# A change to a kernel

A Trainium2 kernel in Tile. Each change is traced through the code before it is run; then its result is given, and at the end why.

## The inputs

From the reference program:

~~~python
D_MODEL = 1024
BATCH = 1
SEQ = 256
DEPTH = 1
ATTN_HEADS = 8
HEAD_DIM = 64
ATTN_WIDTH = ATTN_HEADS * HEAD_DIM
Q_BLOCK = 128
POOL_WINDOWS = (2, 4, 8, 16)
POOL_GROUPS = len(POOL_WINDOWS)
POOL_WIDTH = D_MODEL - ATTN_WIDTH
POOL_GROUP_DIM = POOL_WIDTH // POOL_GROUPS
IN_WIDTH = 3 * ATTN_WIDTH + ATTN_HEADS + POOL_WIDTH
N_EXPERT_GROUPS = 4
EXPERTS_PER_GROUP = 8
TOP_K_EXPERT = 2
D_EXPERT = 256
N_MOD = 6
EPS = 1e-6
NEG_INF = -1e30
FGATE_BIAS_INIT = 3.0
CHUNK = 64
SB_HEADS = 8
SB_HEAD_DIM = 64
SB_WIDTH = SB_HEADS * SB_HEAD_DIM
HG_HEADS = 4
HG_HEAD_DIM = 128
HG_WIDTH = HG_HEADS * HG_HEAD_DIM
N_BRANCH = 2
D_FF = 4 * D_MODEL
IN_COLS = 3 * SB_WIDTH + 4 * HG_WIDTH + N_BRANCH * D_MODEL
_drawn_inputs = setup_inputs
def setup_inputs(seed=0):
    out = dict(first_inputs(seed))
    for name, value in second_inputs(seed + 1).items():
        if name != "x":
            out[name + "_2"] = value
    return out
def setup_inputs(seed=0):
    import zlib
    import numpy as np
    out = dict(_drawn_inputs(seed))
    spreads = {}
    factors = {'norm_mix_g': 6.121,
     'norm_ffn_g': 4.22,
     'b_fgate': 47.405,
     'b_router_group': 8.0,
     'b_router_expert': 8.0,
     'b_gate_2': 6.14,
     'lb_logits_2': 3.237,
     'hg_norm_g_2': 3.585}
    for name, (base, spread) in spreads.items():
        noise = np.random.default_rng([zlib.crc32(name.encode()), seed]).standard_normal(out[name].shape)
        drawn = base * np.exp(spread * noise) if base else spread * noise
        out[name] = __import__('jax').numpy.asarray(drawn.astype(out[name].dtype))
    for name, factor in factors.items():
        out[name] = (out[name] * factor).astype(out[name].dtype)
    return out
~~~

## The kernel

This version passes the check below. Parts that the changes do not touch are left out, as marked.

~~~python
from contextlib import ExitStack
from itertools import chain
import numpy as np
import concourse.bass as bass
import concourse.tile as tile
from concourse import mybir
from concourse.bass import ds
F32 = mybir.dt.float32
F32R = mybir.dt.float32r
BF = mybir.dt.bfloat16
I32 = mybir.dt.int32
AF = mybir.ActivationFunctionType
OP = mybir.AluOpType
AX = mybir.AxisListType
PSUM = bass.MemoryType.PSUM
EPS = 1e-6
C_IO, C_TG, C_TE, C_SEL, C_PRC, C_N = 0, 32, 36, 44, 52, 116
V_C, V_GM, V_GF, V_G1, V_G2, V_BG, V_PS, V_HG, V_LB, V_BF, V_BR, V_BA, V_N = 0, 8, 16, 24, 32, 40, 56, 60, 64, 72, 73, 109, 157
def nb(tag):
    return {"f3": 3, "t5": 5}.get(tag, 4)
class Stream:
    def __init__(self, nc, look):
        self.nc, self.look = nc, look
        self.srcs, self.raw, self.n_load = [], {}, 0
        self.whole, self.halves, self.parts, self.slots = [], [], [], {}
        self.split_pool, self.pool_lo, self.held, self.late = None, False, 0, None
# ... lines 27 to 29 left out
        if split:
            self.halves += [(i, 0), (i, 1)]
        else:
            self.whole.append(i)
    def load_to(self, n):
        while self.n_load < min(n, len(self.srcs)):
            src, slot = self.srcs[self.n_load]
            pool, tag = self.slots[slot]
            t = pool.tile([128, 2048], F32, name=f"w{slot}", tag=tag)
            self.nc.sync.dma_start(t, src)
            self.raw[self.n_load] = t
            self.n_load += 1
    def next(self):
        i = self.whole.pop(0)
        self.load_to(i + 1)
        return self.raw.pop(i)
    def split_to(self, n):
        nc = self.nc
        while len(self.parts) + self.held < n and self.halves:
            i, h = self.halves.pop(0)
            self.load_to(i + 1)
            w = self.raw[i][:, 1024 * h:1024 * h + 1024]
            if h:
                del self.raw[i]
            hi = self.split_pool.tile([128, 1024], F32R, name="whi")
            lo = self.split_pool.tile([128, 1024], F32R, name="wlo")
            nc.scalar.activation(hi, w, AF.Copy)
            low = lambda e, lo=lo, w=w, hi=hi: e.tensor_tensor(lo, w, hi.bitcast(F32), op=OP.subtract)
            if self.late is not None:
                self.late.append(low)
            else:
                low(nc.gpsimd if self.pool_lo else nc.vector)
            self.parts.append((hi, lo))
    def flush(self):
        for f in self.late:
            f(self.nc.vector)
        self.late = None
    def unsplit(self):
        i = self.halves.pop(0)[0]
        self.halves.pop(0)
        self.load_to(i + 1)
        return self.raw.pop(i)
    def next2(self, ahead=True):
        self.split_to(1 + self.held)
        t = self.parts.pop(0)
        if ahead:
            self.split_to(self.look)
        return t
def merge(*chains):
    chains = list(chains)
    while chains:
        for c in list(chains):
            try:
                next(c)
            except StopIteration:
                chains.remove(c)
def tile_kernel(tc, a, out):
    nc = tc.nc
    ctx = ExitStack()
    with ctx:
        ctx.enter_context(tc.manual_schedule())
        body(tc, nc, ctx, a, out)
LOOK, LOOK3 = 2, 3
SOME = (1, 1, 1, 1, 1, 3, 2, 2)
ND = 256
def body(tc, nc, ctx, a, out):
    ring = ctx.enter_context(tc.tile_pool(name="ring", bufs=1))
    hp_ = ctx.enter_context(tc.tile_pool(name="hp", bufs=1))
    cp = ctx.enter_context(tc.tile_pool(name="cp", bufs=1))
    def pad(pool, n):
        pool.tile([128, n // 4], F32, name="pad", bufs=1)
    pad(hp_, 288)
    V, S, G = nc.vector, nc.scalar, nc.gpsimd
    mm = nc.tensor.matmul
    def mmx(out_, l, r, start, stop):
        if len(l) == 1:
            mm(out_, l[0], r[0], start=start, stop=stop)
        else:
            mm(out_, l[0], r[0], start=start, stop=False)
            mm(out_, l[0], r[1], start=False, stop=False)
# ... lines 110 to 116 stand in the diff
    cst = cp.tile([128, C_N], F32, name="cst")
    nc.sync.dma_start(cst, a["cst"])
    jp = cp.tile([128, 128], I32, name="jp")
    G.iota(jp, pattern=[[1, 128]], base=0, channel_multiplier=-1)
    ident = cp.tile([128, 128], F32, name="ident")
    V.tensor_scalar(ident, jp, 0, None, op0=OP.is_equal)
    lt = cp.tile([128, 128], F32, name="lt")
    V.tensor_scalar(lt, jp, 0, None, op0=OP.is_gt)
    S.preload_act_table_set("natural_log_exp_and_others")
    p1 = ExitStack()
    ctx.callback(p1.close)
    ring2 = p1.enter_context(tc.tile_pool(name="ring2", bufs=1))
    p1a = ExitStack()
    ctx.callback(p1a.close)
    wp = p1a.enter_context(tc.tile_pool(name="wp", bufs=LOOK + 1))
    q1 = p1a.enter_context(tc.tile_pool(name="q1", bufs=1))
    ps = p1a.enter_context(tc.tile_pool(name="ps", bufs=1, space=PSUM))
    pad(wp, 32)
    wf = q1.tile([128, 8, 8], F32, name="wf")
    nc.sync.dma_start(wf, a["w_f"])
    wpl = q1.tile([128, 4, 128], F32, name="wpl")
    wr = cp.tile([128, 8, 36], F32, name="wr")
# ... lines 139 to 145 stand in the diff
        lo, _, hi = x.partition("-")
        return range(int(lo), int(hi or lo) + 1)
    plan = plan.split()
    for what, where in zip(plan[::2], plan[1::2]):
        w, split = src[what[0]]
        for i, slot in zip(span(what[1:]), span(where)):
            st.add(w[i], split, slot)
    ones = cp.tile([128, 1], F32, name="ones")
    V.memset(ones, 1.0)
    identb = q1.tile([128, 128], BF, name="identb")
    V.tensor_copy(identb, ident)
    cmb = q1.tile([128, 128], BF, name="cmb")
    V.tensor_scalar(cmb, lt, -1e30, None, op0=OP.mult)
    selb = q1.tile([128, 8], BF, name="selb")
    V.tensor_copy(selb, cst[:, C_SEL:C_SEL + 8])
    ltb = cp.tile([128, 128], BF, name="ltb")
    V.tensor_copy(ltb, lt)
    ones32 = q1.tile([128, 32], F32, name="ones32")
    V.memset(ones32, 1.0)
    onesb = cp.tile([128, 128], BF, name="onesb")
    V.memset(onesb, 1.0)
    cT = vec[:, V_C:V_C + 8]
    ce = q1.tile([128, 8], F32, name="ce")
    S.activation(ce, cT, AF.Exp, scale=-1.0)
    V.tensor_scalar(ce, ce, 1.0, None, op0=OP.add)
    V.reciprocal(ce, ce)
    cs = q1.tile([128, 8, 32], F32, name="cs")
    G.memset(cs, 0.0)
    V.tensor_tensor(cs[:, :, 0], cT, ce, op=OP.mult)
    lbl = vec[:, V_LB:V_LB + 8].rearrange("p (r h) -> p r h", r=2)
    lb = cp.tile([128, 4], F32, name="lb")
    olb = cp.tile([128, 4], F32, name="olb")
    le_ = q1.tile([128, 2, 4], F32, name="le_")
    V.tensor_tensor(lb, lbl[:, 0], lbl[:, 1], op=OP.max)
    V.tensor_tensor(le_, lbl, lb[:, None, :].to_broadcast([128, 2, 4]), op=OP.subtract)
    S.activation(le_, le_, AF.Exp)
    V.tensor_tensor(lb, le_[:, 0], le_[:, 1], op=OP.add)
    V.reciprocal(lb, lb)
    V.tensor_tensor(lb, lb, le_[:, 0], op=OP.mult)
    V.tensor_scalar(olb, lb, -1.0, 1.0, op0=OP.mult, op1=OP.add)
    def nat():
        S.preload_act_table_set("natural_log_exp_and_others")
    def inv_sqrt(dst, v, pool, n):
        w = pool.tile([128, n], F32, name="isw", bufs=2)
        u = pool.tile([128, n], F32, name="isu", bufs=2)
        S.activation(w, v, AF.Ln)
        S.activation(w, w, AF.Exp, scale=-0.5)
        V.scalar_tensor_tensor(u, v, -0.5, w, op0=OP.mult, op1=OP.mult)
        V.tensor_tensor(u, u, w, op=OP.mult)
        V.scalar_tensor_tensor(dst, u, 1.5, w, op0=OP.add, op1=OP.mult)
    def rms_scale(dst, src, pool, sq):
        ss = pool.tile([128, 2], F32, name="ss")
        for t in range(2):
            S.activation(sq[:, t], src[:, t], AF.Square, scale=1.0 / 32.0, accum_out=ss[:, t:t + 1])
        V.tensor_scalar(ss, ss, EPS, None, op0=OP.add)
        inv_sqrt(dst, ss, pool, 2)
    def scale_rows(dst, src, r, t):
        if t == 0:
            V.tensor_scalar(dst[:, t], src[:, t], r[:, t:t + 1], None, op0=OP.mult)
        else:
            S.activation(dst[:, t], src[:, t], AF.Copy, scale=r[:, t:t + 1])
    xn = cp.tile([128, 2, 1024], F32, name="xn")
    r1 = q1.tile([128, 2], F32, name="r1")
    rms_scale(r1, xt, q1, xn)
    for t in range(2):
        scale_rows(xn, xt, r1, t)
    def transposed(ps, tag, src):
        r = []
        for c2 in range(4):
            pt = ps.tile([128, 2, 256], F32, name="ptr", tag=tag, bufs=nb(tag))
            for c in range(2):
                for t in range(2):
                    d = 2 * c2 + c
                    nc.tensor.transpose(pt[:, c, 128 * t:128 * t + 128], src[:, t, 128 * d:128 * d + 128], ident)
            r += [pt[:, 0], pt[:, 1]]
        return r
    xT = transposed(ps, "a", xn)
    modT = cp.tile([128, 6, 8], F32, name="modT")
    def ada_first():
        last = None
        for d in range(9):
            if d < 8:
# ... lines 228 to 233 left out
                S.activation(mr, pa[:, 0:256], AF.Copy)
            if last:
# ... lines 236 to 238 left out
                V.tensor_tensor(modT[:, 0:2, d - 1], pl[:, 256:258], vec[:, V_BA + d - 1:V_BA + 16:8], op=OP.add)
                yield
            last = pa, mr
    def ada_next(g):
# ... lines 243 to 257 left out
        S.activation(mr, p, AF.Copy)
        yield
        p = ps.tile([128, 4, 128], F32, name="pa", tag="m", bufs=2)
        for b in range(4):
            nc.tensor.transpose(p[:, b], mr[:, 128 * b:128 * b + 128], ident)
        V.tensor_tensor(modT[:, 2 * g:2 * g + 2].rearrange("p m (d b) -> p b (m d)", b=4), p[:, :, 0:128:32],
                        vec[:, V_BA + 16 * g:V_BA + 16 * g + 16].rearrange("p (j b) -> p b j", b=4), op=OP.add)
# ... lines 265 to 270 left out
    V.tensor_tensor(wfl, wf, wfh.bitcast(F32), op=OP.subtract)
    def evac_split(pool, src, hi, lo, scale=1.0, bias=None, v=0):
        t = pool.tile([128, 256], F32, name="evt", bufs=3)
        if v:
            if bias is None:
                S.activation(t, src, AF.Copy, scale=scale)
# ... lines 277 to 280 left out
        else:
# ... lines 282 to 285 left out
            S.activation(hi, t, AF.Copy)
            G.tensor_tensor(lo, t, hi.bitcast(F32), op=OP.subtract)
    A1 = q1.tile([128, 8], F32, name="A1")
    hT = hp_.tile([128, 8, 256], F32R, name="hT", tag="hT")
    hL = hp_.tile([128, 8, 256], F32R, name="hL", tag="hL")
    for d, _ in enumerate(ada_first()):
        V.scalar_tensor_tensor(A1[:, d:d + 1], mod(1)[:, d:d + 1], 1.0, vec[:, V_GM + d:V_GM + d + 1], op0=OP.add, op1=OP.mult)
        evac_split(q1, xT[d], hT[:, d], hL[:, d], A1[:, d:d + 1], mod(0)[:, d:d + 1], v=d % 2)
# ... lines 294 to 304 left out
    for k in range(8):
        mmx(pf[0:8], (wfh[:, k], wfl[:, k]), (hT[:, k], hL[:, k]), start=(k == 0), stop=(k == 7))
    fz = q1.tile([8, 256], F32, name="fz", tag="mr", bufs=2)
    S.activation(fz, pf[0:8], AF.Identity, bias=vec[0:8, V_BF:V_BF + 1])
    fa = q1.tile([8, 256], F32, name="fa", tag="mr", bufs=2)
    S.activation(fa, fz, AF.Abs)
    S.activation(fa, fa, AF.Exp, scale=-1.0)
    S.activation(fa, fa, AF.Ln, bias=ones[0:8])
    V.scalar_tensor_tensor(fz, fz, 0.0, fa, op0=OP.min, op1=OP.subtract)
    fF = q1.tile([8, 256], F32, name="fF")
    V.tensor_tensor_scan(fF, ones[0:8].to_broadcast([8, 256]), fz, 0.0, op0=OP.mult, op1=OP.add)
# ... lines 316 to 319 left out
    def feat(w, dst, scale=1.0):
        p = ps.tile([128, 256], F32, name="pp", tag="a", bufs=4)
        for k in range(8):
            mmx(p, sub(w, slice(None), slice(128 * k, 128 * k + 128)), (hT[:, k], hL[:, k]), start=(k == 0), stop=(k == 7))
        S.activation(dst, p, AF.Copy, scale=scale)
# ... lines 325 to 331 left out
    for i in range(2):
        pv = [ps.tile([128, 256], F32, name="pv", tag="a", bufs=4) for t in range(2)]
        for kh in range(2):
            w = st.next2()
            for k in range(4 * kh, 4 * kh + 4):
                for t in range(2):
                    mmx(pv[t], (hT[:, k, 128 * t:128 * t + 128], hL[:, k, 128 * t:128 * t + 128]),
                        sub(w, slice(None), slice(256 * (k % 4), 256 * (k % 4) + 256)), start=(k == 0), stop=(k == 7))
            some(i + kh < 2)
        for t in range(2):
            S.activation(vt[:, t, 256 * i:256 * i + 256], pv[t], AF.Copy)
# ... lines 343 to 357 left out
    def pool_out(g):
# ... lines 359 to 361 left out
        evac_split(q1, p, catH[:, i], catL[:, i], vec[:, V_PS + g:V_PS + g + 1])
# ... lines 363 to 369 left out
    def scores(hp):
# ... lines 371 to 378 left out
        for h in pair:
            for t in range(2):
                mm(sc[h][:, SL[t]], selb[0:96, h:h + 1].to_broadcast([96, 128]), F3[0:96, 0:128 * (t + 1)], start=False, stop=False)
# ... lines 382 to 402 left out
    def turned(hp):
        for h in (2 * hp, 2 * hp + 1):
            p_ = prob.pop(h)
            pt = ps.tile([128, 384], F32, name="pT", tag="a", bufs=4)
            nc.tensor.transpose(pt[:, 0:128], p_[:, 256:384], ident)
            nc.tensor.transpose(pt[:, 128:256], p_[:, 0:128], ident)
            nc.tensor.transpose(pt[:, 256:384], p_[:, 128:256], ident)
            PT[h] = PTs[h % 2]
            if h % 2:
                V.tensor_copy(PT[h], pt)
            else:
                S.activation(PT[h], pt, AF.Copy)
# ... lines 415 to 443 left out
    def rows_of(ps, tag, m, dst):
        pgs = []
        for h in range(2):
            p = ps.tile([128, 4, 128], F32, name="pgb", tag=tag, bufs=4)
            for c in range(4):
                nc.tensor.transpose(p[:, c], mod(m)[:, 4 * h + c:4 * h + c + 1].to_broadcast([128, 128]), ident)
            pgs.append(p)
        yield
        for h, p in enumerate(pgs):
            S.activation(dst[:, 512 * h:512 * h + 512], p.rearrange("p c d -> p (c d)"), AF.Copy)
        yield
    ss2 = cp.tile([128, 2, 2], F32, name="ss2")
    def residual(acc, gain, dst, h, t, pool, ss):
        c = slice(512 * h, 512 * h + 512)
        m = pool.tile([128, 512], F32, name="rm", tag=("vt", "kT")[t])
        if gain is not None:
            V.tensor_tensor(m, acc, gain[:, c], op=OP.mult)
# ... lines 461 to 464 left out
    def row_product(ps, tag, actT, n_k, st, hook=None, last=0):
# ... lines 466 to 491 left out
    A2 = cp.tile([128, 8], F32, name="A2")
    SH2 = mod(3)
    def token_block(pool, ps, tag, h2T, t):
        for b in range(2):
            pt = ps.tile([128, 4, 128], F32, name="pn", tag=tag, bufs=4)
            for c in range(4):
                d = 4 * b + c
                nc.tensor.transpose(pt[:, c], xn[:, t, 128 * d:128 * d + 128], ident)
            for c in range(4):
                d = 4 * b + c
                o = h2T[:, d, 128 * t:128 * t + 128]
                if b:
                    S.activation(o, pt[:, c], AF.Identity, scale=A2[:, d:d + 1], bias=SH2[:, d:d + 1])
                else:
                    V.tensor_scalar(o, pt[:, c], A2[:, d:d + 1], SH2[:, d:d + 1], op0=OP.mult, op1=OP.add)
    xT = []
    def turned1(t, h):
        pt = ps.tile([128, 4, 128], F32, name="pn", tag="a", bufs=4)
        for c in range(4):
            d = 4 * h + c
            nc.tensor.transpose(pt[:, c], xt[:, t, 128 * d:128 * d + 128], ident)
        o = xT[0][:, 4 * h:4 * h + 4, 128 * t:128 * t + 128]
        if t:
            S.activation(o, pt, AF.Copy)
        else:
            V.tensor_copy(o, pt)
    gbf = cp.tile([128, 1024], F32, name="gbf", tag="gbf")
    br = q1.tile([128, 36], F32, name="br")
    pb = ps.tile([128, 36], F32, name="pb", tag="s", bufs=2)
    pl = ps.tile([128, 2, 36], F32, name="pl", tag="s", bufs=2)
    def logits(t, ks):
        for k in ks:
            mm(pl[:, t], xT[0][:, k, 128 * t:128 * t + 128], wr[:, k], start=(k == 0), stop=(k == 7))
    units = iter(range(4))
    gb = []
    def between():
        n = next(units)
        if n == 0:
            pool_end(0)
            turned(3)
        elif n == 1:
            pool_out(0)
            values(3)
            gb.append(q1.tile([128, 1040], F32, name="gb", tag="scr2")[:, 0:1024])
            list(rows_of(ps, "a", 2, gb[0]))
        some(1)
    acc = row_product(ps, "a", (catH, catL), 8, st, between)
    for t in range(2):
        residual(acc[t], gb[0], xt, 0, t, q1, ss2)()
    step = []
    def after(acc=None):
        n = len(step)
        step.append(n)
        if n == 0:
            V.scalar_tensor_tensor(A2, mod(4), 1.0, vec[:, V_GF:V_GF + 8], op0=OP.add, op1=OP.mult)
            for k in range(8):
                mm(pb, SH2[:, k:k + 1].to_broadcast([128, 128]), wr[:, k], start=(k == 0), stop=(k == 7))
            V.tensor_tensor(br, pb, vec[:, V_BR:V_BR + 36], op=OP.add)
            V.tensor_tensor(wr, wr, A2[:, :, None].to_broadcast([128, 8, 36]), op=OP.mult)
        elif n == 1:
            xT.append(q1.tile([128, 2048], F32, name="x1T", tag="scr").rearrange("p (d t) -> p d t", d=8))
            turned1(0, 0)
            turned1(1, 0)
        elif n == 3:
            residual(acc[0], gb[0], xt, 1, 0, q1, ss2)()
        elif n == 4:
            turned1(0, 1)
            logits(0, range(8))
    acc = row_product(ps, "a", (catH, catL), 8, st, after, 2)
    residual(acc[1], gb[0], xt, 1, 1, q1, ss2)()
    logits(1, range(4))
    gate5 = rows_of(ps, "a", 5, gbf)
    next(gate5)
    turned1(1, 1)
    logits(1, range(4, 8))
    r2 = row_norm(ss2, q1, cp.tile([128, 2], F32, name="r2"))
    next(gate5)
    L = cp.tile([128, 2, 36], F32, name="L")
    for t in range(2):
        V.scalar_tensor_tensor(L[:, t], pl[:, t], r2[:, t:t + 1], br, op0=OP.mult, op1=OP.add)
    for t in range(2):
        S.activation(xn[:, t], xt[:, t], AF.Copy, scale=r2[:, t:t + 1])
    p1a.close()
    p2 = ExitStack()
    ctx.callback(p2.close)
# ... lines 577 to 584 stand in the diff
    n = 0
    for g in range(8):
        for i in range(12):
            slot = extra[n - n_s] if n_s <= n < n_s + n_x else slots[(n if n < n_s else n - n_s - n_x) % n_s]
            st.add(a["w_gu"][g, i] if i < 8 else a["w_dn"][g, i - 8], False, slot)
            n += 1
    n = 0
    for name in ("w_in2", "w_o", "w_out2", "w_ff"):
        for i in range(a[name].shape[0]):
            st.add(a[name][i], True, (2, 1, 0, 3)[n % 4])
            n += 1
    q2 = p2.enter_context(tc.tile_pool(name="q2", bufs=1, reuse_waits="tile"))
    def rt(shape, name, dt=F32):
        return q2.tile([128] + shape, dt, name=name)
    def bc(x, n):
        return x[:, :, None].to_broadcast([128, 2, n])
    def first_best(src, shape, weights, name):
        n = shape[-1]
        full = [128] + shape
        m = rt(shape[:-1], name + "m")
        o = rt(shape, name + "o")
        b = rt(shape[:-1], name + "b")
        V.tensor_reduce(m, src, axis=AX.X, op=OP.max)
        yield o, m
        V.tensor_tensor(o, src, m[..., None].to_broadcast(full), op=OP.is_equal)
        yield
        for w in (weights[:, None, :], weights[:, None, None, :]):
            if len(w.shape) == len(full):
                V.tensor_tensor(o, o, w.to_broadcast(full), op=OP.mult)
        yield
        V.tensor_reduce(b, o, axis=AX.X, op=OP.max)
        yield
        V.tensor_tensor(o, o, b[..., None].to_broadcast(full), op=OP.is_equal)
    lg = L[:, :, 0:4]
    LE = L[:, :, 4:36].rearrange("p t (g e) -> p t g e", g=4)
    eg, tp = rt([2, 4], "eg"), rt([2], "tp")
    ga = first_best(lg, [2, 4], cst[:, C_TG:C_TG + 4], "g")
    fa = first_best(LE, [2, 4, 8], cst[:, C_TE:C_TE + 8], "a")
    og, gm = next(ga)
    o1, m1 = next(fa)
    V.tensor_tensor(eg, lg, bc(gm, 4), op=OP.subtract)
    S.activation(eg, eg, AF.Exp)
    merge(fa, ga)
    le2 = rt([2, 4, 8], "le2")
    V.scalar_tensor_tensor(le2, o1, -1e38, LE, op0=OP.mult, op1=OP.add)
    V.tensor_reduce(tp, eg, axis=AX.X, op=OP.add)
    fb = first_best(le2, [2, 4, 8], cst[:, C_TE:C_TE + 8], "b")
    o2, m2 = next(fb)
    ed = rt([2, 4], "ed")
    V.tensor_tensor(ed, m2, m1, op=OP.subtract)
    S.activation(ed, ed, AF.Exp)
    og8 = og[:, :, :, None].to_broadcast([128, 2, 4, 8])
    wt = rt([2, 2, 4], "wt")
    def weights():
        V.tensor_tensor(o1, o1, og8, op=OP.mult)
        yield
        V.scalar_tensor_tensor(wt[:, 0], ed, 1.0, bc(tp, 4), op0=OP.add, op1=OP.mult)
        yield
        V.reciprocal(wt[:, 0], wt[:, 0])
        yield
        V.tensor_tensor(wt[:, 1], wt[:, 0], ed, op=OP.mult)
    merge(fb, weights())
    V.tensor_tensor(o2, o2, og8, op=OP.mult)
    selb2 = rt([2, 4, 8], "sel", BF)
    V.tensor_tensor(selb2, o1, o2, op=OP.add)
    pm = p2.enter_context(tc.tile_pool(name="pm", bufs=1, space=PSUM, reuse_waits="tile"))
    pacc = [[pm.tile([128, 512], F32, name="y", tag="y", bufs=4) for h in range(2)] for t in range(2)]
    for t in range(2):
        for h in range(2):
            mm(pacc[t][h], ident, xt[:, t, 512 * h:512 * h + 512], start=True, stop=False)
    sv = selb2.rearrange("p t g e -> p t (g e)")
    prk = pm.tile([128, 3, 32], F32, name="prk", tag="t", bufs=4)
    mm(prk[:, 0], ltb, sv[:, 0], start=True, stop=True)
    mm(prk[:, 1], onesb, sv[:, 0], start=True, stop=False)
    mm(prk[:, 1], ltb, sv[:, 1], start=False, stop=True)
    mm(prk[:, 2], onesb, sv[:, 0], start=True, stop=False)
    mm(prk[:, 2], onesb, sv[:, 1], start=False, stop=True)
    for o, i in ((o1, 0), (o2, 1)):
        V.tensor_tensor(o, o, wt[:, i][..., None].to_broadcast([128, 2, 4, 8]), op=OP.mult)
    val = rt([2, 32], "val")
    V.scalar_tensor_tensor(val, prk[:, 0:2], 1.0, sv, op0=OP.add, op1=OP.mult)
    V.tensor_scalar(val, val, -1.0, None, op0=OP.add)
    comb = rt([2, 4, 8], "comb")
    most = rt([1], "most")
    mosti = rt([1], "mosti", I32)
    cv = comb.rearrange("p t g e -> p t (g e)")
    hg, pw = {}, {}
    slot_of = {}
    def gather(g):
        P = slot_of[g] = q2.tile([128, 2, 4, 32], F32, name="P", bufs=2)
        vb = val[:, :, 4 * g:4 * g + 4]
        V.tensor_tensor(P, vb[:, :, :, None].to_broadcast([128, 2, 4, 32]),
                        cst[:, None, None, C_IO:C_IO + 32].to_broadcast([128, 2, 4, 32]), op=OP.is_equal)
        Pf = P.rearrange("p t e c -> p t (e c)")
        hg[g] = q2.tile([128, 8, 128], F32, name="hg", tag="hg", bufs=2)
        pgs = []
        for b in range(2):
            pg = pm.tile([128, 4, 128], F32, name="pg", tag="t", bufs=4)
            for d in range(4):
                for t in range(2):
                    mm(pg[:, d], xn[:, t, 512 * b + 128 * d:512 * b + 128 * d + 128], Pf[:, t], start=(t == 0), stop=(t == 1))
            pgs.append(pg)
        if g == 0:
            V.tensor_tensor(comb, o1, o2, op=OP.add)
            V.tensor_reduce(most, prk[:, 2], axis=AX.X, op=OP.max)
            V.tensor_copy(mosti, most)
        for b, pg in enumerate(pgs):
            for d in range(4):
                c = 4 * b + d
                if b:
                    S.activation(hg[g][:, c], pg[:, d], AF.Identity, scale=A2[:, c:c + 1], bias=SH2[:, c:c + 1])
                else:
                    V.tensor_scalar(hg[g][:, c], pg[:, d], A2[:, c:c + 1], SH2[:, c:c + 1], op0=OP.mult, op1=OP.add)
    def spread(g):
        P = slot_of.pop(g)
        Pw = q2.tile([128, 2, 4, 32], F32, name="Pw", bufs=2)
        cb = cv[:, :, 4 * g:4 * g + 4]
        V.tensor_tensor(Pw, P, cb[:, :, :, None].to_broadcast([128, 2, 4, 32]), op=OP.mult)
        pt = pm.tile([128, 256], F32, name="ppw", tag="t", bufs=4)
        for t in range(2):
            nc.tensor.transpose(pt[:, 128 * t:128 * t + 128], Pw[:, t].rearrange("p e c -> p (e c)"), ident)
        pw[g] = q2.tile([128, 256], F32, name="pw", bufs=2)
# ... lines 707 to 717 stand in the diff
    ss3 = cp.tile([128, 2, 2], F32, name="ss3")
    ss4 = cp.tile([128, 2, 2], F32, name="ss4")
    def gained(h, t):
        V.tensor_tensor(xt[:, t, 512 * h:512 * h + 512], pacc[t][h], gain[:, 512 * h:512 * h + 512], op=OP.mult)
    def squares3(h, t):
        jk = q2.tile([128, 512], F32, name="jk", tag="O", bufs=3)
        S.activation(jk, pacc[t][h], AF.Square, scale=1.0 / 32.0, accum_out=ss3[:, t, h:h + 1])
    def turn(ps, tag, h, t, x_, gcol):
        pt = ps.tile([128, 4, 128], F32, name="ptr", tag=tag, bufs=nb(tag))
        for c in range(4):
            d = 4 * h + c
            nc.tensor.transpose(pt[:, c], xt[:, t, 128 * d:128 * d + 128], ident)
        g = vec[:, gcol + 4 * h:gcol + 4 * h + 4]
        def out():
            V.tensor_tensor(x_, pt, g[:, :, None].to_broadcast([128, 4, 128]), op=OP.mult)
        return out
    def split(h, t, x_, hi, lo, v):
        o = (slice(None), slice(4 * h, 4 * h + 4), slice(128 * t, 128 * t + 128))
        S.activation(hi[o], x_, AF.Copy)
        (V if v else G).tensor_tensor(lo[o], x_, hi[o].bitcast(F32), op=OP.subtract)
    def beyond():
        rv = nc.values_load(mosti[0:1, 0:1], min_val=0, max_val=256)
        with tc.If(rv > 32):
            with tc.tile_pool(name="qo", bufs=1, side="right", reuse_waits="tile") as qo:
                cov = qo.tile([128, 2, 32], F32, name="cov")
                V.scalar_tensor_tensor(cov, val, 31.5, cv, op0=OP.is_ge, op1=OP.mult)
                h2T = qo.tile([128, 8, 256], F32, name="h2T")
                for t in range(2):
                    token_block(qo, pm, "t", h2T, t)
                with tc.For_i(0, 8, 1) as gi:
                    for j in range(4):
                        pgu = [pm.tile([128, 256], F32, name="pguo", tag="t", bufs=4) for _ in range(4)]
                        for kh in range(2):
                            w = qo.tile([128, 4, 512], F32, name="wo", tag="wo")
                            nc.gpsimd.dma_start(w, a["w_gu"][ds(gi, 1), 4 * kh:4 * kh + 4, :, 512 * j:512 * j + 512].rearrange("o k p c -> p (o k) c"))
                            for k in range(4):
                                for m in range(4):
                                    mm(pgu[m], w[:, k, 128 * m:128 * m + 128], h2T[:, 4 * kh + k],
                                       start=(kh + k == 0), stop=(kh == 1 and k == 3))
                        sg = qo.tile([128, 512], F32, name="sg")
                        ao = qo.tile([128, 2, 256], F32, name="ao")
                        for f in range(2):
                            x_ = sg[:, 256 * f:256 * f + 256]
                            S.activation(x_, pgu[f], AF.Silu)
                            V.tensor_tensor(ao[:, f], pgu[2 + f], x_, op=OP.mult)
                        w = qo.tile([128, 2, 2, 512], F32, name="wo", tag="wo")
                        for f in range(2):
                            for h in range(2):
                                nc.gpsimd.dma_start(w[:, f, h], a["w_dn"][ds(gi, 1), 2 * h + f, :, 512 * j:512 * j + 512].rearrange("o p c -> p (o c)"))
                        for t in range(2):
                            for h in range(2):
                                py = pm.tile([128, 512], F32, name="pyo", tag="t", bufs=4)
                                for f in range(2):
                                    mm(py, ao[:, f, 128 * t:128 * t + 128], w[:, f, h], start=(f == 0), stop=(f == 1))
                                c = slice(512 * h, 512 * h + 512)
                                V.tensor_tensor(sg, py, gbf[:, c], op=OP.mult)
                                V.tensor_scalar(sg, sg, cov[:, t, j:j + 1], None, op0=OP.mult)
                                mm(pacc[t][h], ident, sg, start=False, stop=False)
                    nx = qo.tile([128, 2, 32], F32, name="nx")
                    V.tensor_copy(nx, cov)
# ... lines 778 to 783 stand in the diff
            w = st.next()
            if g and k == 4:
                scatter(g - 1, 0, O.pop((g - 1, 0)))
            for j in range(4):
                mm(pgu[32 * j:32 * j + 32], hg[g][:, k, 32 * j:32 * j + 32], w[:, 512 * j:512 * j + 512],
                   start=(k == 0), stop=(k == 7))
        act = q2.tile([128, 256], F32, name="act", bufs=2)
        S.activation(act, pgu[:, 0:256], AF.Silu)
# ... lines 792 to 805 stand in the diff
            scatter(g - 1, 1, O.pop((g - 1, 1)))
        if g == 0:
            spread(0)
        if g < 7:
            gather(g + 1)
            spread(g + 1)
        pt = pm.tile([128, 2, 128], F32, name="pat", tag="t", bufs=4)
        for f in range(2):
            nc.tensor.transpose(pt[:, f], act[:, 128 * f:128 * f + 128], ident)
        aT = q2.tile([128, 2, 128], F32, name="aT", bufs=2)
        V.tensor_copy(aT, pt)
        for h in range(2):
            pd = pm.tile([128, 512], F32, name="pd", tag="t", bufs=4)
            for f in range(2):
                w = st.next()
                for j in range(4):
                    mm(pd[32 * j:32 * j + 32], aT[:, f, 32 * j:32 * j + 32], w[:, 512 * j:512 * j + 512],
                       start=(f == 0), stop=(f == 1))
                if (g, h, f) == (7, 1, 0):
                    scatter(7, 0, O.pop((7, 0)))
                    for t in range(2):
                        gained(0, t)
                        squares3(0, t)
            if (g, h) == (7, 1):
                st.load_to(st.n_load + 4)
                outs = [turn(pm, "t", 0, t, xg[:, 0:4, 128 * t:128 * t + 128], V_G1) for t in range(2)]
            O[g, h] = q2.tile([128, 512], F32, name="O", bufs=3)
            V.tensor_tensor(O[g, h], pd, gbf[:, 512 * h:512 * h + 512], op=OP.mult)
    hT = hp_.tile([128, 8, 256], F32R, name="hT", tag="hT")
    hL = hp_.tile([128, 8, 256], F32R, name="hL", tag="hL")
    w = st.unsplit()
    wh, wl = (st.split_pool.tile([128, 2, 512], F32R, name=n) for n in ("whi", "wlo"))
    w_ = w.rearrange("p (i c) -> p i c", i=2)[:, :, 512:1024]
    S.activation(wh, w_, AF.Copy)
    G.tensor_tensor(wl, w_, wh.bitcast(F32), op=OP.subtract)
    scatter(7, 1, O.pop((7, 1)))
    for f in outs:
        f()
    for t in range(2):
        gained(1, t)
        squares3(1, t)
    p2.close()
    p1.close()
    p3 = ExitStack()
    ctx.callback(p3.close)
    q3 = p3.enter_context(tc.tile_pool(name="q3", bufs=1, reuse_waits="tile"))
    pad(q3, 736)
    p4 = ExitStack()
    ctx.callback(p4.close)
    q4 = p4.enter_context(tc.tile_pool(name="q4", bufs=1, reuse_waits="tile"))
    pq = p3.enter_context(tc.tile_pool(name="pq", bufs=1, space=PSUM, side="right", reuse_waits="tile"))
    hgm = q4.tile([128, 450], I32, name="hgm")
    nc.sync.dma_start(hgm, a["hgm"])
    pend, done = [], []
    def later(f=None):
        due = pend[:] if len(done) > 2 else []
        del pend[:len(due)]
        then = [g() for g in due]
        st.split_to(st.look)
        for g in then:
            g = g() if callable(g) else None
            if callable(g):
                pend.append(g)
        if f:
            pend.append(f)
    def feat3(w, act, k0=0, n_k=8):
        p = pq.tile([128, 256], F32, name="pp", tag="f3", bufs=3)
        for k in range(n_k):
            mmx(p, sub(w, slice(None), slice(128 * (k0 + k), 128 * (k0 + k) + 128)), (act[0][:, k], act[1][:, k]),
                start=(k == 0), stop=(k == n_k - 1))
        return p
    def token_rows(dst):
        for i in range(2):
            pv = pq.tile([128, 2, 256], F32, name="pv", tag="f3", bufs=3)
            for kh in range(2):
                w = st.next2(False)
                for k in range(4 * kh, 4 * kh + 4):
                    for t in range(2):
                        mmx(pv[:, t], (hT[:, k, 128 * t:128 * t + 128], hL[:, k, 128 * t:128 * t + 128]),
                            sub(w, slice(None), slice(256 * (k % 4), 256 * (k % 4) + 256)), start=(k == 0 and t == 0), stop=(k == 7 and t == 1))
# ... lines 886 to 888 left out
            def out(pv=pv, c=slice(256 * i, 256 * i + 256)):
                for t in range(2):
                    S.activation(dst[:, t, c], pv[:, t], AF.Copy, scale=r34[:, t:t + 1])
            later(out)
            yield
    H = (hT, hL)
    early = []
    def part(i, k0, k1):
        for k in range(k0, k1):
            if k < 4:
                mm(early[i], w[:, 1024 * i + 128 * k:1024 * i + 128 * k + 128], xg[:, k], start=(k == 0), stop=False)
            else:
                c = slice(128 * (k - 4), 128 * (k - 3))
                mmx(early[i], (wh[:, i, c], wl[:, i, c]), (hT[:, k], hL[:, k]), start=False, stop=(k == 7))
    for i in range(2):
        early.append(pq.tile([128, 2, 256], F32, name="pe", tag="t5", bufs=5)[:, 0])
        part(i, 0, 2)
        if i == 0:
            outs = [turn(pq, "t5", 1, t, xg[:, 4:8, 128 * t:128 * t + 128], V_G1) for t in range(2)]
# ... lines 908 to 912 left out
    def split1(h, t, e):
        split(h, t, xg[:, 4 * h:4 * h + 4, 128 * t:128 * t + 128], hT, hL, e)
# ... lines 915 to 917 left out
    st.pool_lo = True
    st.split_to(1)
    def squares4(h, t):
        x_ = xt[:, t, 512 * h:512 * h + 512]
# ... lines 922 to 929 left out
    st.pool_lo = False
# ... lines 931 to 933 left out
    v34 = cp.tile([128, 2, 2], F32, name="v34")
    r34 = cp.tile([128, 2, 2], F32, name="r34")
# ... lines 936 to 938 left out
    inv_sqrt(r34.rearrange("p n t -> p (n t)"), v34.rearrange("p n t -> p (n t)"), cp, 4)
    r3, r34 = r34[:, 1], r34[:, 0]
    dg = q4.tile([128, 2, 128], F32, name="dg", tag="sp")
    for t in range(2):
        V.tensor_scalar(dg[:, t], ident, r34[:, t:t + 1], -1.0, op0=OP.mult, op1=OP.mult)
    rb = cp.tile([128, 256], F32, name="rb")
    def scaled():
        for t in range(2):
            V.tensor_scalar(xt[:, t], xt[:, t], r3[:, t:t + 1], None, op0=OP.mult)
    def product():
# ... lines 949 to 954 left out
        if i == 2:
            prb = pq.tile([128, 256], F32, name="prb", tag="t5", bufs=5)
            mm(prb, nones, dg.rearrange("p t d -> p (t d)"), start=True, stop=True)
            S.activation(rb, prb, AF.Copy)
# ... lines 959 to 1002 left out
    def gate(i, direct):
        g = (gA, gB)[i // 8][:, i % 8]
        p = product()
        def out():
            V.tensor_tensor(g, p, rb, op=OP.mult)
            if direct:
                return lambda: S.activation(g, g, AF.Sigmoid, bias=vec[:, V_BG + i:V_BG + i + 1])
# ... lines 1010 to 1012 left out
    e, on = gb_, iv
# ... lines 1014 to 1025 left out
        V.tensor_tensor_scan(fl(b), fl(qt), fl(gb_), 0.0, op0=OP.mult, op1=OP.add)
# ... lines 1027 to 1033 left out
    def h_same():
        p = pq.tile([128, 4, 4], F32, name="pA", tag="t5", bufs=5)
        x_ = q4.tile([128, 4, 4], F32, name="same")
        V.scalar_tensor_tensor(x_, gk[:, :, 0::64], -1.0, gq[:, :, 0::64], op0=OP.mult, op1=OP.mult)
        yield
        mm(p, nones, x_, start=True, stop=True)
        yield
        V.copy_predicated(AT[:, :, :, 0::64], hgm[:, None, None, 448:450].to_broadcast([128, 2, 4, 2]),
# ... lines 1042 to 1044 left out
    def h_diff(lv):
        bv, ev = lvv(b, lv), lvv(e, lv)
        m = 1 << lv
        ref = (bv[:, :, 1, 0:1] if lv < 6 else bv[:, :, 0, m - 1:m]).to_broadcast([128, 512 // m, m])
# ... lines 1049 to 1061 left out
        V.tensor_tensor(ko, ki, ke, op=OP.mult)
        if lv:
            V.tensor_tensor(lvv(qt, lv)[:, :, 1], lvv(gq, lv)[:, :, 1], lvv(e, lv)[:, :, 1], op=OP.mult)
    def h_pairs(lv):
# ... lines 1066 to 1075 left out
        mask = hgm[:, 64 * lv:64 * lv + 64].rearrange("p (n m) -> p n m", m=m)[:, None].to_broadcast(shape)
# ... lines 1077 to 1079 left out
    def h_diff_x():
        S.activation(eB, c4(b)[:, :, 1:3, 63], AF.Exp)
        G.tensor_tensor(c4(e)[:, :, 1], c4(b)[:, :, 1, 63:64].to_broadcast([128, 4, 64]), c4(b)[:, :, 1], op=OP.subtract)
    def h_decay_x():
# ... lines 1084 to 1087 left out
        V.tensor_tensor(c4(kt)[:, :, 0], c4(kt)[:, :, 0], eB[:, :, 0:1].to_broadcast([128, 4, 64]), op=OP.mult)
        V.tensor_tensor(c4(qt)[:, :, 3], c4(qt)[:, :, 3], eB[:, :, 1:2].to_broadcast([128, 4, 64]), op=OP.mult)
    def h_pairs_x():
        p = pairs(kt, qt, 0, 1)
        yield
        S.activation(AX_, p, AF.Copy)
# ... lines 1094 to 1109 left out
    def h_norm():
        V.tensor_scalar(sh, sh, EPS, None, op0=OP.add)
        inv_sqrt(rh.rearrange("p t h -> p (t h)"), sh.rearrange("p t h -> p (t h)"), q4, 8)
        for t in range(2):
            V.tensor_tensor(on[:, t].rearrange("p (h d) -> p h d", h=4), hpo[t],
                            rh[:, t, :, None].to_broadcast([128, 4, 128]), op=OP.mult)
    oh = []
    def h_gated(h):
# ... lines 1118 to 1121 left out
        for t in range(2):
            nc.tensor.transpose(p[:, 128 * t:128 * t + 128], on[:, t, 128 * h:128 * h + 128], ident)
        yield
        t_ = q4.tile([128, 256], F32, name="sgt", bufs=2)
        V.scalar_tensor_tensor(t_, p, vec[:, V_HG + h:V_HG + h + 1], sg[:, h], op0=OP.mult, op1=OP.mult)
        yield
        S.activation(oh[0][:, h], t_, AF.Copy)
        G.tensor_tensor(oh[1][:, h], t_, oh[0][:, h].bitcast(F32), op=OP.subtract)
    ltv = lt[:, None, None, :].to_broadcast([128, 2, 2, 128])
    nui_, nones_ = (q4.tile([128, 128], F32R, name=n) for n in ("nui", "nones_"))
    def rounded():
        V.scalar_tensor_tensor(nui_, ident, -1.0, lt, op0=OP.add, op1=OP.add)
# ... lines 1134 to 1137 left out
    def s_logits(hp):
# ... lines 1139 to 1149 left out
        S.activation(l, l, AF.Exp, scale=-1.0)
        S.activation(l, l, AF.Ln, bias=ones)
# ... lines 1152 to 1156 left out
        V.tensor_tensor(diag(x_), diag(x_), ltv, op=OP.mult)
        yield
        hi = q4.tile([128, 2, 384], F32R, name="spH", tag="l")
        lo = cp.tile([128, 2, 384], F32R, name="spL", tag="gbf")
        S.activation(hi, x_, AF.Copy)
# ... lines 1162 to 1186 left out
    def raw_gates(i):
        for j in (2 * i, 2 * i + 1):
            g = (gA, gB)[j // 8][:, j % 8]
            S.activation(g, g, AF.Sigmoid, bias=vec[:, V_BG + j:V_BG + j + 1])
# ... lines 1191 to 1199 left out
    side = {}
    def at(slot, f, *args):
        side.setdefault(slot, []).append((f, args))
# ... lines 1203 to 1216 left out
    for i, slots in enumerate(((18, 21, 25), (22, 25, 27), (26, 29, 31), (30, 34, 37))):
        for slot, f in zip(slots, (s_logits, s_weights, s_values)):
# ... lines 1219 to 1224 left out
    def aside(slot):
# ... lines 1226 to 1233 left out
        for f, args in side.pop(slot, []):
# ... lines 1235 to 1241 left out
    mH = hp_.tile([128, 8, 256], F32R, name="mH", tag="hT")
    mL = hp_.tile([128, 8, 256], F32R, name="mL", tag="hL")
# ... lines 1244 to 1246 left out
    def branch_hg(f, w):
# ... lines 1248 to 1252 left out
        def split():
            S.activation(mH[:, f], gB[:, f], AF.Copy)
# ... lines 1255 to 1266 left out
    ss5 = cp.tile([128, 2, 2], F32, name="ss5")
    ss6 = cp.tile([128, 2, 3], F32, name="ss6")
# ... lines 1269 to 1281 left out
    def after2(acc=None):
# ... lines 1283 to 1287 left out
        elif n == 3:
            residual(acc[0], None, xt, 1, 0, q4, ss5)()
        elif n == 4:
            st.late = []
        elif n == 5:
            turn2(1, 0, lambda: residual(acc[1], None, xt, 1, 1, q4, ss5))
            st.flush()
    acc = row_product(pq, "t5", (mH, mL), 8, st)
    for t in range(2):
        residual(acc[t], None, xt, 0, t, q4, ss5)()
    acc = row_product(pq, "t5", (mH, mL), 8, st, after2, 2)
    p4.close()
    q5 = p3.enter_context(tc.tile_pool(name="q5", bufs=1, reuse_waits="tile"))
    pad(q5, 64)
    gain = q5.tile([128, 1024], F32, name="gain2")
    nc.scalar.dma_start(gain, a["gain"][1:2].to_broadcast([128, 1024]))
    hid = {}
    def ff1(b, first=0):
        aH = q5.tile([128, 8, 256], F32R, name="aH", bufs=2)
        aL = q5.tile([128, 8, 256], F32R, name="aL", bufs=2)
        def split(f, s):
            S.activation(aH[:, f], s, AF.Copy)
# ... lines 1310 to 1337 left out
    def ff2(b):
# ... lines 1339 to 1359 left out
        for t in range(2):
            add(facc[t][0], t, 0, 0, gain)
# ... lines 1362 to 1371 left out
        G.tensor_tensor(xt[:, 0, 512:1024], xt[:, 0, 512:1024], gain[:, 512:1024], op=OP.mult)
# ... lines 1373 to 1390 left out
    f2 = cp.tile([128, 2], F32, name="f2")
    ov = out.rearrange("(t p) d -> p t d", p=128)
    def squares(t, c, m, n):
        jk = q5.tile([128, 512], F32, name="jk", bufs=2)
        S.activation(jk[:, 0:m], xt[:, t, c:c + m], AF.Square, scale=1.0 / 32.0, accum_out=ss6[:, t, n:n + 1])
    def add(p, t, c, n=None, gain=None):
        m = p.shape[-1]
        o = xt[:, t, c:c + m]
# ... lines 1399 to 1401 left out
        if gain is not None:
            V.tensor_tensor(o, o, gain[:, c:c + m], op=OP.mult)
    def scale(t):
        v = cp.tile([128, 5], F32, name="v6", bufs=2)
# ... lines 1406 to 1415 left out
    def last(t, r):
        x0, x1 = xt[:, t, 0:512], xt[:, t, 512:1024]
        if t:
            S.activation(x0[:, 0:256], x0[:, 0:256], AF.Copy, scale=r)
            V.tensor_scalar(x0[:, 256:512], x0[:, 256:512], r, None, op0=OP.mult)
            V.scalar_tensor_tensor(x1, x1, r, gain[:, 512:1024], op0=OP.mult, op1=OP.mult)
        else:
            S.activation(x0, x0, AF.Copy, scale=r)
            G.tensor_tensor(x1, x1, r.to_broadcast([128, 512]), op=OP.mult)
# ... lines 1425 to 1447 left out
        before = (s // (2 * h) == t // (2 * h)) & ((s // h) % 2 == 0)
# ... lines 1449 to 1451 left out
def _layout(x):
# ... lines 1453 to 1468 left out
    r["vec"] = np.concatenate(
# ... lines 1470 to 1473 left out
    r["gain"] = np.stack([x["norm_final_g"], x["final_g_2"]])
# ... lines 1475 to 1514 left out
~~~

## The check

Each version is built for the chip and then run in the instruction-level simulator with its race detector on. The run must end, and the outputs must be finite and agree with the reference within bounds. A version can fail by a data race, a semaphore race, a deadlock, NaN or inf, wrong values, a read of memory that it has not written, or a refusal by the build. The simulator fills memory that was never written with NaN and refuses most reads of bytes that still belong to an earlier tile. Tile gives a tile its slot at its first write; tiles of one tag take their slots in the order in which the code first writes them, while other ready work may be reordered; a deadlock over slots is found when the kernel is built.

## Change 1, to the kernel above

~~~diff
--- before.py
+++ after.py
@@ -110,7 +110,7 @@
             mm(out_, l[1], r[0], start=False, stop=stop)
     def sub(t, *ix):
         return tuple(x[ix] for x in t)
-    xt = cp.tile([128, 2, 1024], F32, name="xt")
+    xt = cp.tile([128, 2, 1024], F32, name="xt", tag="xt")
     nc.sync.dma_start(xt, a["x"])
     vec = cp.tile([128, V_N], F32, name="vec")
     nc.sync.dma_start(vec, a["vec"])
@@ -139,7 +139,7 @@
     st = Stream(nc, LOOK)
     st.split_pool = wp
     st.slots.update({i: (ring if i < 4 else ring2, f"w{i}") for i in range(11)})
-    st.slots.update({15: (hp_, "hT"), 16: (hp_, "hL")})
+    st.slots.update({15: (hp_, "hT"), 16: (hp_, "hL"), 18: (cp, "xt")})
     plan = "a0-7 0-7 i0-4 0-4 b0-3 5-8 i5 9 b4 10 b5 5 i6 6 b6-7 7-8 c0 0 i7 1 c1-2 2-3 o0 8 c3 10 c4 5 c5 7 o1 0 c6 4 c7 2 o2 3 o3 10"
     src = {"a": (a["w_ada"][0], 0), "b": (a["w_ada"][1], 0), "c": (a["w_ada"][2], 0), "i": (a["w_in"], 1), "o": (a["w_out"], 1)}
     def span(x):
@@ -577,8 +577,8 @@
     pr = ExitStack()
     ctx.callback(pr.close)
     ring3 = pr.enter_context(tc.tile_pool(name="ring3", bufs=1, side="right", reuse_waits="tile"))
-    extra = (11, 12, 13, 14, 17)
-    st.slots.update({i: (ring3, f"w{i}") for i in extra})
+    extra = (11, 12, 13, 14, 17, 18, 19)
+    st.slots.update({i: (ring3, f"w{i}") for i in extra if i != 18})
     n_pre = len(st.srcs)
     slots = [9, 15, 16, 5, 7, 2, 1, 0, 3, 6, 4, 8, 10]
     n_s, n_x = len(slots), len(extra)
@@ -707,11 +707,6 @@
         V.tensor_copy(pw[g], pt)
     gather(0)
     st.load_to(n_pre + n_s + n_x)
-    gain = q2.tile([128, 1024], F32, name="gain")
-    grow = q2.tile([1, 1024], F32, name="grow")
-    nc.scalar.dma_start(grow, a["gain"][0:1])
-    onesf = q2.tile([128, 128], F32, name="onesf")
-    V.memset(onesf, 1.0)
     def scatter(g, h, o):
         for t in range(2):
             mm(pacc[t][h], pw[g][:, 128 * t:128 * t + 128], o, start=False, stop=(g == 7))
@@ -778,6 +773,7 @@
                     V.tensor_copy(cov[:, :, 0:28], nx[:, :, 4:32])
     xg = xn.rearrange("p t (d m) -> p (t d) m", m=256)
     O = {}
+    xt = cp.tile([128, 2, 1024], F32, name="x2", tag="xt")
     for g in range(8):
         pgu = pm.tile([128, 512], F32, name="pgu", tag="t", bufs=4)
         for k in range(8):
@@ -792,14 +788,17 @@
         V.tensor_tensor(act, pgu[:, 256:512], act, op=OP.mult)
         if g == 2:
             pr.close()
-            st.load_to(n_pre + 44)
+            st.load_to(n_pre + 46)
             beyond()
             wp3 = ctx.enter_context(tc.tile_pool(name="wp3", bufs=LOOK3 + 1, side="right", reuse_waits="tile"))
             st.split_pool, st.look = wp3, LOOK3
+            gp = p2.enter_context(tc.tile_pool(name="gp", bufs=1, side="right", reuse_waits="tile"))
+            gain = gp.tile([128, 1024], F32, name="gain")
             for h in range(2):
-                pt = pm.tile([128, 512], F32, name="pgn", tag="t", bufs=4)
-                mm(pt, onesf[0:1], grow[:, 512 * h:512 * h + 512], start=True, stop=True)
-                S.activation(gain[:, 512 * h:512 * h + 512], pt, AF.Copy)
+                pt = pm.tile([128, 4, 128], F32, name="pgn", tag="t", bufs=4)
+                for c in range(4):
+                    nc.tensor.transpose(pt[:, c], vec[:, V_G1 + 4 * h + c:V_G1 + 4 * h + c + 1].to_broadcast([128, 128]), ident)
+                S.activation(gain[:, 512 * h:512 * h + 512], pt.rearrange("p c d -> p (c d)"), AF.Copy)
         if g == 7:
             nat()
         if g:
~~~

### Trace

1. The hunks, in order.
 - `xt` gets the tag "xt" in `cp` (one buffer, 8192 bytes per partition).
 - Stream slot 18 maps to `(cp, "xt")`.
 - `extra` grows from 5 to 7 entries. Slot 19 joins `ring3`; slot 18 does not.
 - `gain`, `grow`, `onesf`, the scalar-queue DMA and the memset leave `q2`.
 - `xt` is rebound to a new tile `x2`, tag "xt".
 - `load_to(n_pre + 44)` becomes `n_pre + 46`. `gain` moves to a right-side pool `gp` and is built by eight transposes of `vec` columns at `V_G1`, through `pm` tag "t".

2. Old `xt` against slot 18. Is old `xt` dead when the weight lands? The expert loads use `slot = extra[n - n_s] if n_s <= n < n_s + n_x`, with n_s = 13 and n_x = 7. So n = 13..19 take slots 11, 12, 13, 14, 17, 18, 19, and n = 18 (g = 1, i = 6) goes into tag "xt". Its DMA is written in `st.load_to(n_pre + n_s + n_x)`, after `gather(0)`. The last reads of old `xt` are `S.activation(xn[:, t], xt[:, t], AF.Copy, ...)` and the four `mm(pacc[t][h], ident, xt[...])`, all earlier in the code. The slot wait covers them, and `beyond` reads `xn`, not `xt`. This closes.

3. Slot 18 against `x2`. The weight n = 18 is read at g = 1, k = 6. The first write of `x2` is `gained(0, t)` at (g, h, f) = (7, 1, 0). Closures `gained` and `turn` look `xt` up when called, so they see `x2`. `turned1` ran earlier on the old tile. Half 0 is written by `gained(0, t)` before `turn(pm, "t", 0, ...)`, and half 1 by `gained(1, t)` before `turn(pq, "t5", 1, ...)`. Slot 18 is not in `slots`, so it takes one weight only. This closes.

4. Space. While `ring3` is open it gains one 8192-byte tile, and `q2` loses 4096 + 4096 + 512 = 8704 bytes, a net shrink of 512. After `pr.close()`, `wp3` takes 2 names × 4 buffers × 4096 = 32768 and `gp` 4096, together 36864. `ring3` before the change held 40960 there, and `q2` is 8704 smaller. No growth.

5. Pool order. `gp` lies above `wp3` on the right and belongs to `p2`. `p2.close()` unwinds it first, while `wp3` stays in `ctx`. The last use of this `gain` is `gained(1, t)`, just before `p2.close()`. This closes.

6. The load count at g = 2. How far ahead may the ring be loaded at this point? `st.next()` is called 8 times per group for `w_gu` and 4 times for `w_dn`.
 - g = 0 consumes n = 0..11.
 - g = 1 consumes n = 12..23.
 - At g = 2 the k loop consumes n = 24..31, then the `if g == 2` block runs.
 - n = 32 is the first `w_dn` weight of g = 2. It is taken only in the later `for h ... for f ... w = st.next()`.

7. The old numbers. With n_s + n_x = 18, n >= 18 uses slots[(n - 18) % 13]. `load_to(n_pre + 44)` ends with n = 43, index 25 % 13 = 12, slot 10. The previous tile in that slot is n = 30, already read at k = 6. Every slot asked for had had its reads written.

8. The new numbers. With n_s + n_x = 20, n >= 20 uses slots[(n - 20) % 13].
 - First load beyond the initial 20: n = 20, index 0, slot 9, previous tile n = 0, consumed.
 - Middle: n = 33, index 13 % 13 = 0, slot 9, previous n = 20, consumed.
 - n = 44: 24 % 13 = 11, slot 8, previous n = 31, consumed at k = 7.
 - n = 45: 25 % 13 = 12, slot 10, previous n = 32 (12 % 13 = 12, slot 10), not consumed.

 Is n = 45 really requested? The loop `while self.n_load < min(n, len(self.srcs))` with n = n_pre + 46 issues relative indices through 45, and 96 expert sources exist. It is.

9. Does one buffer matter? Slot 10 is `(ring2, "w10")`, and `ring2` has bufs=1. The first write of tile 45, `self.nc.sync.dma_start(t, src)`, is written before the reads of tile 32 in the `w_dn` matmuls. Tile 45 needs the slot that tile 32 holds, and tile 32 is released only after those reads.

10. Can the reads of 32 move ahead of the DMA? Between them stands `beyond()`, with `with tc.If(rv > 32)`. The contents of a conditional are one unit and do not interleave with outside instructions. The body also runs under `tc.manual_schedule()`, which keeps code order on each engine. The reads of 32 also need `aT`, made from `act` after this block. So the DMA waits for the release, the release waits for matmuls placed after the conditional, and the code after waits behind the DMA. The old lookahead exceeded no consumed tile; the new one does by exactly one. The extra two entries moved the ring phase by two, while only one tile of slack (n = 44's predecessor 31) existed.

11. The new transposes. Each reads a `vec` column broadcast to [128, 128] with the fp32 `ident`, as `rows_of` does with `mod(m)`. Four fill one 2 KiB bank of tag "t". The Trainium skill's PSUM page says four 128×128 transposes packed in one bank are fine, since nothing accumulates. ScalarE reads the bank after them. Legal.

12. The values of `gain`. It used to be `a["gain"][0:1]`, which is `norm_final_g`. It is now `vec` at `V_G1`. `turn` still multiplies the already gained `xt` by `V_G1`, so `V_G1` looks like the next block's norm gain, a different vector. The lines that fill `r["vec"]` are left out, and so are the drawn values, so whether the two agree numerically stays open. It would be a wrong-value fault, met only by a kernel that runs.

13. Weighing. The aliasing of `xt`, the space and the pool order all hold. The load of n = 45 into slot 10 before tile 32 is read is certain on every schedule and is met while the kernel is built. The doubtful source of `gain` comes later. The forecast is a deadlock over slot `w10`.

Verdict before the run: it deadlocks (chance of passing: 5 in 100).

### Result

The version deadlocked.

~~~text
DeadlockException: Deadlock detected!
Tile w10_2001 (needed by I-2002, InstDMACopy from kernel.py::39) is waiting for a slot of tag 'w10' (without tag= or offset=, a tile's tag is its name) of pool 'ring2' (bufs=1); all of that tag's slots are held by w10_1975.
If the tiles on a line above must be live at the same time, raise bufs= for their tag or give some of them another tag.
  line 1510, in kernel: with tile.TileContext(nc) as tc:
~~~

## Trying a fix

Step 8 found it: `st.load_to(n_pre + 46)` requests relative tile 45, whose slot is 10. The message's `w10_2001` is that tile. Its holder `w10_1975` is tile 32, a `w_dn` weight of g = 2 whose reads are written only after this load.

~~~diff
--- before.py
+++ after.py
@@ -789,5 +789,5 @@
         if g == 2:
             pr.close()
-            st.load_to(n_pre + 46)
+            st.load_to(n_pre + 45)
             beyond()
             wp3 = ctx.enter_context(tc.tile_pool(name="wp3", bufs=LOOK3 + 1, side="right", reuse_waits="tile"))
~~~

The load now ends with tile 44 in slot 8, whose predecessor 31 was read at k = 7. Tile 45 is loaded by its own `next()`, after tile 32 is read. Slots 18 and 19 and the smaller `q2` stay. The remaining risk is the hidden one of step 12: `gain` from `V_G1` instead of `norm_final_g`, wrong unless the drawn vectors agree. Neither is scaled by a printed factor that names `norm_final_g`, so agreement is likely but unproved. Chance of passing: 80 in 100.

The patched version gave wrong values.

~~~text
output 0 (1, 256, 1024): relative error 7.595e-02 (under 2e-2 is asked for); farthest at (0, 78, 76): -1.5413674116134644 for -2.0685532093048096
~~~

### A second try, on top of the first

The deadlock is gone: the first patch cured it, and the fault of step 12 now shows. Output 0 has a relative error of 7.595e-02 where under 2e-2 is asked for. Before the change `gain` was row 0 of `a["gain"]`, and `_layout` stacks that row from `norm_final_g`. The change builds it from `vec` at `V_G1`, yet `turn` multiplies the gained `xt` by `V_G1` again, so that vector is applied twice and `norm_final_g` never. A per-column error of this kind fits finite wrong values such as -1.5413674116134644 for -2.0685532093048096. A repair has to bring `norm_final_g` into all 128 partitions. A broadcast DMA of row 0 into the `gp` tile does so in the form already used for `gain2`, needs no `grow` or `onesf`, and keeps the new pool.

~~~diff
--- before.py
+++ after.py
@@ -795,9 +795,5 @@
             gp = p2.enter_context(tc.tile_pool(name="gp", bufs=1, side="right", reuse_waits="tile"))
             gain = gp.tile([128, 1024], F32, name="gain")
-            for h in range(2):
-                pt = pm.tile([128, 4, 128], F32, name="pgn", tag="t", bufs=4)
-                for c in range(4):
-                    nc.tensor.transpose(pt[:, c], vec[:, V_G1 + 4 * h + c:V_G1 + 4 * h + c + 1].to_broadcast([128, 128]), ident)
-                S.activation(gain[:, 512 * h:512 * h + 512], pt.rearrange("p c d -> p (c d)"), AF.Copy)
+            nc.scalar.dma_start(gain, a["gain"][0:1].to_broadcast([128, 1024]))
         if g == 7:
             nat()
~~~

`gain` again holds `norm_final_g` in every partition before `gained` reads it, and `V_G1` is applied once, in `turn`. The 4096 bytes of `gp` are unchanged, and two tiles of tag "t" fall away. The DMA may wait for earlier users of that space on the right, all written before it, so no cycle over slots is expected. The remaining risk is a second source of wrong values, such as the shared tag "xt", which steps 2 and 3 found sound. Chance of passing: 88 in 100.

The patched version passed the check.

The first run clears the deadlock and, by its wrong values, refutes that forecast's "agreement is likely", a guess at left-out lines. The last pass, in the simulator and not on a chip, bears out row 0 of `a["gain"]`. Both patches cure their faults. Given up are the one tile of lookahead that would deadlock and the transposes in place of a DMA. Columns of `norm_final_g` added to `vec` would be another place to mend.

## Why change 1 failed

Two rules decide the case. With `bufs=1`, a load waits for every read of the tile in its slot, also for reads written after the load. It deadlocks when those reads cannot be ordered ahead of it. Here they need `aT`, made from the `pat` tile of tag "t". By the check's text, tiles of one tag are first written in code order, so `pat` comes after the tiles of that tag inside the conditional of `beyond()`. That the waiting load in turn holds back the conditional is inferred; the message names only the tile and its holder. Before the change the call ended at n = 43, whose previous tile, n = 30, had been read.

The second rule is about values: a line that builds a tile in a new way must take it from the same source. Before the change `gain` held `norm_final_g`, the gain of the norm that ends the first block, while `V_G1` is applied separately in `turn`. The deadlock hid this, because no program was built. The two runs separate the faults: with only the load count mended the values are wrong, and with the source mended as well the check passes. What fills `V_G1` stands in left-out lines. The runs show only that it does not serve as `norm_final_g`.

On a chip. The build stops while the instructions are being ordered, so no program exists and nothing reaches a chip.

The trace in hindsight. The forecast was right, and by the true cause. Step 8 decided it: n = 45 takes slot 10, held by the unread n = 32.

Step 10's "moved the ring phase by two" is true but decides nothing: with either count of extras the previous tile is n - 13 for n from 33 on, so n = 44 was the last safe load before and after. Its claim that `tc.manual_schedule()` "keeps code order" on each engine holds.

Step 12's doubt, that `gain` now came from `V_G1` instead of `a["gain"][0:1]`, was well founded. It was a second fault behind the deadlock, and the drawn vectors do not agree. The pass of the patched version supports steps 2 to 5 on the shared `xt` slot, space and pool order, since it keeps all of them.

To carry over. When a prefetch count over a ring of single-buffer slots is raised, find the last tile whose reads are already written at that call and add the ring length; here 31 + 13 = 44 is the last index that is safe by code order alone, with 5 one-time extra slots and with 7 alike. Beyond it the load is safe only if the reads it waits for can be ordered ahead of it. The rule holds while the first unread tile (here n = 32) itself lies in the repeating part of the ring. A build failure says nothing of values: when a change also swaps the source of a tile, settle that doubt separately, since it shows only once the kernel runs.
